# A change to a kernel

A Trainium2 kernel in raw Bass. Each change is traced through the code before it is run; then its result is given, and at the end why.

## The inputs

From the reference program:

~~~python
D_MODEL = 1024
BATCH = 1
SEQ = 256
DEPTH = 2
DEC_BATCH = 8
DEC_SEQ = 1
PAST_LEN = 1024
PAGE_SIZE = 128
N_A_LAYERS = DEPTH // 2
N_B_LAYERS = DEPTH - N_A_LAYERS
A_HEADS = 4
A_INNER = 2 * D_MODEL
A_HEAD_DIM = A_INNER // A_HEADS
A_CONV_W = 4
A_CHUNK = 64
B_HEADS = 16
B_KV_HEADS = 4
B_GROUP = B_HEADS // B_KV_HEADS
B_HEAD_DIM = D_MODEL // B_HEADS
WINDOW = 128
N_BUCKETS = 32
MAX_DISTANCE = 128
P_HEADS = 8
N_KEYS = 128
N_EXPERTS = N_KEYS * N_KEYS
D_KEY = 256
P_TOPK = 16
P_BLOCK = 128
DN_ALPHA = (2 * DEPTH) ** 0.25
DN_BETA = (8 * DEPTH) ** -0.25
LN_EPS = 1e-5
NEG_INF = -1e30
kernel_name = 'yoco_mlstm_swa_sink_peer_step'
~~~

The reference program's inputs, by name, type and shape:

~~~text
x_prompt: float32 [1, 256, 1024]
x_sample: float32 [8, 1, 1024]
state_mlstm_C: float32 [1, 8, 4, 512, 512]
state_mlstm_n: float32 [1, 8, 4, 512]
state_mlstm_m: float32 [1, 8, 4]
state_mlstm_conv: float32 [1, 8, 3, 2048]
cache_k_win: float32 [8, 128, 4, 64]
cache_v_win: float32 [8, 128, 4, 64]
a_w_in: float32 [1, 1024, 4104]
a_b_in: float32 [1, 4104]
a_conv_w: float32 [1, 4, 2048]
a_conv_b: float32 [1, 2048]
a_w_q: float32 [1, 4, 512, 512]
a_w_k: float32 [1, 4, 512, 512]
a_w_v: float32 [1, 4, 512, 512]
a_w_out: float32 [1, 2048, 1024]
kv_w: float32 [1024, 512]
b_w_q: float32 [1, 1024, 1024]
b_w_o: float32 [1, 1024, 1024]
b_sinks: float32 [1, 16]
rel_bias: float32 [32, 16]
ln_mix_g: float32 [2, 1024]
ln_mix_b: float32 [2, 1024]
ln_ffn_g: float32 [2, 1024]
ln_ffn_b: float32 [2, 1024]
peer_w_q: float32 [2, 1024, 2048]
peer_subkeys: float32 [2, 8, 2, 128, 128]
peer_u: float32 [2, 16384, 1024]
peer_v: float32 [2, 16384, 1024]
~~~

## The kernel

This version passes the check below. Parts that the changes do not touch are left out, as marked.

~~~python
from contextlib import ExitStack
import numpy as np
import concourse.bass as bass
from concourse import mybir
F32 = mybir.dt.float32
U32 = mybir.dt.uint32
ALU = mybir.AluOpType
ACT = mybir.ActivationFunctionType
AX = mybir.AxisListType
P = 128
D = 1024
TP = 256
NSM = 8
T = TP + NSM
DC = D // P
INNER = 2048
IC = INNER // P
HA = 4
DH = INNER // HA
HC = DH // P
# ... lines 21 to 23 left out
HB = 16
HD = 64
WINDOW = 128
NB = 32
PH = 8
NK = 128
TOPK = 16
DEPTH = 2
ALPHA = (2 * DEPTH) ** 0.25
# ... lines 33 to 35 left out
RING = 4
XPW = 3 + TP + 4 * NSM
BIASW = 3 * WINDOW
U_IN = 0
U_QKV = U_IN + 2 * IC
U_OUT = U_QKV + 6 * HA
U_PQ = [U_OUT + 2 * DC, 0]
U_U = [U_PQ[0] + 2 * PH, 0]
U_V = [U_U[0] + NK, 0]
U_KV = U_V[0] + NK
U_BQ = U_KV + 4
U_BO = U_BQ + DC
U_PQ[1] = U_BO + DC
U_U[1] = U_PQ[1] + 2 * PH
U_V[1] = U_U[1] + NK
N_UNITS = U_V[1] + NK
PHASES = [("pool", U_IN, U_QKV), ("pe", U_QKV, U_PQ[0]), ("pool", U_PQ[0], U_V[0]), ("dve", U_V[0], U_KV),
          ("pe", U_KV, U_BQ), ("pool", U_BQ, U_BO), ("pe", U_BO, U_PQ[1]), ("pool", U_PQ[1], U_V[1]),
          ("dve", U_V[1], N_UNITS)]
def _before(n, *kinds):
    return sum(max(0, min(n, b) - a) for kind, a, b in PHASES if kind in kinds)
def n_split(n):
    return _before(n, "pool", "dve")
COLS = {}
_at = 0
for _n, _c in (("mix_g", 2 * DC), ("mix_b", 2 * DC), ("ffn_g", 2 * DC), ("ffn_b", 2 * DC), ("eps", 1)):
# ... lines 62 to 66 left out
for _n, _c in (("b_in", 2 * IC), ("conv_w", CONV_W * IC), ("conv_b", IC), ("causal", P), ("fold", NSM)):
# ... lines 68 to 71 left out
_at = 0
for _n, _c in (("ident", P), ("iota", P), ("ones", P)):
    CONSTS[_n] = (_at, _c)
# ... lines 75 to 83 stand in the diff
def build(nc, io):
    with ExitStack() as ctx:
        _build(nc, io, ctx)
def _build(nc, io, ctx):
    def sb(name, shape, dt=F32):
        return ctx.enter_context(nc.sbuf_tensor(name, shape, dt))
    sems = {}
    def sem(name):
        if name not in sems:
            sems[name] = ctx.enter_context(nc.semaphore(name))
        return sems[name]
    f32r = mybir.dt.float32r
    n_big, n_x = NK * T, DC * T
    sizes = [("big", n_big), ("raw", RING * 1024), ("halves", 4096), ("xh", n_x), ("xl", n_x), ("scb", 4096),
             ("top", 528 + 2 * 256 + 2 * 128 + 384 + 768), ("const", NCONST), ("cols", NCOLS)]
# ... lines 99 to 110 left out
    big = area("big")
# ... lines 112 to 115 left out
    xh = rounded("xh", "xh", [P, DC, T])
    xl = rounded("xl", "xl", [P, DC, T])
    wsplit = rounded("wsplit", "scb", [P, 4, 2, T])
    xh_f, xl_f, split_f, wsplit_f = (v[:].bitcast(F32) for v in (xh, xl, split, wsplit))
# ... lines 120 to 122 left out
    def col(name, i):
        return cols[:, COLS[name][0] + i:COLS[name][0] + i + 1]
    ident, iota, ones = cst("ident"), cst("iota"), cst("ones")
# ... lines 126 to 141 left out
    top = area("top")
    carve = carver(top)
    tmp = carve(528)
# ... lines 145 to 156 left out
    pa = ctx.enter_context(nc.psum_tensor("pa", [P, 4, 512], F32))
    pb = ctx.enter_context(nc.psum_tensor("pb", [P, 4, 512], F32))
    carve = carver(big)
    so = carve(IC, T)
# ... lines 161 to 189 left out
    xc = big[:, n_big - IC * T:].rearrange("p (c t) -> p c t", t=T)
# ... lines 191 to 195 left out
    carve = carver(top)
# ... lines 197 to 205 left out
    carve = carver(big)
# ... lines 207 to 212 left out
    bias = carve(HB, 2 * WINDOW)
# ... lines 214 to 216 left out
    ot = carve(DC, T)
# ... lines 218 to 220 left out
    mx = carve(2, 4)
    sx = carve(2, 4)
    dx = carve(2, 4)
# ... lines 224 to 232 stand in the diff
    scores = scb.rearrange("p (a h n) -> p a h n", a=2, n=NK)
    score_of = [scores[:, 0], scores[:, 1], pb[:, :, :].rearrange("p b (h n) -> p (b h) n", n=NK)]
    hot = scb.rearrange("p (s k t n) -> p s k t n", s=2, k=2, t=8)
    landed = [sem(f"unit_landed_{k}") for k in range(RING)]
    units_used = sem("units_used")
    halves_used = sem("halves_used")
    high_done = sem("high_done")
    low_done = {k: sem(f"low_done_{k}") for k in ("pool", "dve")}
# ... lines 241 to 253 stand in the diff
        sp.dma_start(x, io["x"]).then_inc(sem("x_in"), 16)
        for k in range(RING):
            sp.dma_start(ring[:, k, :], io["units"][k]).then_inc(landed[k], 16)
# ... lines 257 to 264 left out
        for kind, a, b in PHASES:
            done = _before(a, kind)
            b = min(b, N_UNITS - RING)
            with sp.Fori(0, (b - a) // RING) as it:
                for k in range(RING):
                    if kind == "pe":
                        sp.wait_ge(units_used, it * RING + (done + k + 1))
                    else:
                        sp.wait_ge(low_done[kind], it * (2 * RING) + 2 * (done + k + 1))
                    sp.dma_start(ring[:, k, :], io["units"][it * RING + (a + RING + k)]).then_inc(landed[k], 16)
    @block.tensor
    def _(pe):
        unit = [0]
        group = [0]
        def mm(out, lhs, rhs, start=True, stop=True):
            return pe.matmul(out, lhs, rhs, start=start, stop=stop)
        def next_unit():
            n = unit[0]
            pe.wait_ge(landed[n % RING], 16 * (n // RING + 1))
            unit[0] += 1
            return ring[:, n % RING, :]
        def next_bank():
            g = group[0]
            if g >= 4:
                pe.wait_ge(evacuated, g - 3)
            group[0] += 1
            return pa[:, g % 4, :]
        def project(src, n_tiles):
            for _ in range(n_tiles):
                w = next_unit()
                out = next_bank()
                for k in range(DC):
                    last = mm(out[:, 0:T], w[:, k * P:(k + 1) * P], src[:, k, :], k == 0, k == DC - 1)
                last.then_inc(units_used, 1)
        def three(out, w_set, w_at, high, low, first, last):
            w = slice(w_at, w_at + P)
# ... lines 301 to 330 stand in the diff
                if a:
                    pe.wait_ge(sem("scores_copied"), 2 * L + a)
                for h in range(2 * PH):
                    last = mm(pb[0:n, h // 4, (h % 4) * NK:(h % 4 + 1) * NK], pq[:, h, t0:t0 + n], skeys[:, h, :])
                last.then_inc(sem("scores_done"), 1)
            base, g0 = unit[0], group[0]
            low0 = 2 * _before(base, "pool")
            assert base % RING == 0 and base == U_U[L]
            def u_unit(it, i):
                pe.wait_ge(evacuated, it * RING + (g0 + i - 3))
                x_tile(pa[:, (g0 + i) % 4, 0:T], "pool", it * (2 * RING) + (low0 + 2 * i + 2), n_split(base) + i)
            with pe.Fori(0, TURN_AT // RING) as it:
# ... lines 343 to 345 left out
            for a, (t0, n) in enumerate(TILES):
                for b, src in enumerate((sel_i, sel_j)):
                    pe.transpose(pb[:, b, t0:t0 + n], src[0:n, a, :], ident[0:n, 0:n])
# ... lines 349 to 351 left out
            for i in range(TURN_AT, SPREAD_AT):
# ... lines 353 to 374 left out
            unit[0] += NK
            group[0] += NK
            pe.wait_ge(sem("gates_applied"), n0 + SETS)
            pe.wait_ge(evacuated, group[0])
            base = unit[0]
            low0 = 2 * _before(base, "dve")
            def y_unit(low_count, w_count, k, first=False, last=False):
                pe.wait_ge(sem("w_low"), w_count)
                for half in range(2):
                    pe.wait_ge(low_done["dve"], low_count - 1 + half)
                    for c in range(4):
                        out = (pa, pb)[half][:, c, 0:T]
                        ins = three(out, 2 * (k % 2) + half, c * P, wsplit[:, k, 0, :], wsplit[:, k, 1, :], first, last)
# ... lines 388 to 396 left out
            unit[0] += NK
# ... lines 398 to 401 left out
            for k in range(DC):
                last = mm(pb[0:HA, g, 0:T], w_gate[:, k, g * HA:(g + 1) * HA], x[:, k, :], k == 0, k == DC - 1)
# ... lines 404 to 411 stand in the diff
            pe.transpose(pb[:, 2, 8 + s * HA:8 + (s + 1) * HA], rows[0:HA, 7, s * P:(s + 1) * P], ident[0:HA, 0:HA])
        pe.transpose(pb[:, 2, 16:20], em_row[0:HA].rearrange("p a b -> p (a b)"), ident[0:HA, 0:HA])
# ... lines 414 to 416 left out
        def head_project(h):
            if h >= 2:
                pe.wait_ge(sem("head_done"), h - 1)
            if h == 0:
                pe.wait_ge(sem("conv_done"), IC)
            for part in range(2):
                for _ in range(2):
                    w = next_unit()
                    for m in range(2):
                        out = next_bank()
# ... lines 427 to 429 left out
                    last.then_inc(units_used, 1)
            if h == 0:
                pe.wait_ge(sem("gate_cols_kept"), 1)
            for u in range(2):
                w = next_unit()
                for k in range(2):
                    kk = 2 * u + k
                    src = xp[:, h * HC + kk, :]
                    rhs = w[:, k * DH:(k + 1) * DH]
                    mm(pb[:, 0, :], src[:, 3:3 + P], rhs, kk == 0, kk == HC - 1)
                    mm(pb[:, 1, :], src[:, 3 + P:3 + TP], rhs, kk == 0, kk == HC - 1)
                    last = mm(pb[0:NSM, 2, :], src[:, TP + 6:XPW:4], rhs, kk == 0, kk == HC - 1)
                last.then_inc(units_used, 1)
        def head_prompt(h):
# ... lines 444 to 459 left out
            mm(pb[:, 3, P:TP], ones[:, 0:P], p1, False, True).then_inc(sem("den_done"), 1)
# ... lines 461 to 506 left out
        for h in range(HA):
            if h:
                pe.wait_ge(sem("head_gated"), h)
            if h + 1 < HA:
                head_project(h + 1)
# ... lines 512 to 529 stand in the diff
            for k in range(4):
                kk = 4 * u + k
                rhs = w[:, k * 256:(k + 1) * 256]
                mm(pb[:, 0, 0:256], x[:, kk, 0:P], rhs, kk == 0, kk == DC - 1)
# ... lines 534 to 540 stand in the diff
        def att_scores(i):
            blk, g4 = groups[i]
            if i >= 2:
                pe.wait_ge(sem("att_scored"), i - 1)
            for e in range(4):
                half, c = e // 2, 2 * g4 + e % 2
                r = slice(half * HD, (half + 1) * HD)
                nk = P * (blk + 1)
                last = mm(pa[:, 2 * (i % 2) + e // 2, (e % 2) * 256:(e % 2) * 256 + nk],
                          qb[r, c, blk * P:(blk + 1) * P], ktb[r, c // 4, 0:nk])
            last.then_inc(sem("att_scores"), 1)
        def att_values(i):
# ... lines 553 to 564 left out
            for e in range(4):
                half, c = e // 2, 2 * g4 + e % 2
                g = 2 * (c // 4) + half
                for s in range(blk + 1):
                    last = mm(pb[half * HD:(half + 1) * HD, 2, (e % 2) * P:(e % 2 + 1) * P],
# ... lines 570 to 587 left out
        for b in range(NSM):
            for G in range(2):
                o = 256 + (b * 2 + G) * 8
# ... lines 591 to 597 stand in the diff
    @block.scalar
    def _(act):
        group = [0]
        chain = [0]
        def link(ins):
            chain[0] += 1
            ins.then_inc(sem("act_chain"), 1)
            act.wait_ge(sem("act_chain"), chain[0])
        def bank(units):
            kind = [k for k, a, b in PHASES if a < units <= b][0]
            if kind == "pe":
                act.wait_ge(units_used, _before(units, "pe"))
            else:
                act.wait_ge(halves_used, 2 * n_split(units))
            group[0] += 1
            return pa[:, (group[0] - 1) % 4, 0:T]
        def high(slot, n, count, landed_count, used_count=None):
            act.wait_ge(landed[slot], landed_count)
            for half in range(2):
                if used_count is not None:
                    act.wait_ge(halves_used, used_count + half)
                nc.scalar.copy(split[:, 2 * (n % 2) + half, 0, :], ring[:, slot, half * 512:(half + 1) * 512]).then_inc(
                    high_done, 1)
        def high_at(u):
            n = n_split(u)
            high(u % RING, n, 0, 16 * (u // RING + 1), 2 * n - 3 if n >= 2 else None)
        def high_loop(it, u):
# ... lines 625 to 638 stand in the diff
                src = bank(U_PQ[L] + h + 1)
                high_at(U_PQ[L] + h + 2)
                nc.scalar.copy(pq[:, h, :], src).then_inc(evacuated, 1)
            for a, (t0, n) in enumerate(TILES[0:2]):
                act.wait_ge(sem("scores_done"), 3 * L + a + 1)
                nc.scalar.copy(score_of[a].rearrange("p h n -> p (h n)"),
                               pb[:, :, :].rearrange("p b n -> p (b n)")).then_inc(sem("scores_copied"), 1)
            g0 = group[0]
# ... lines 647 to 661 stand in the diff
                last = nc.scalar.activation(v, v, ACT.Exp)
            last.then_inc(sem("best_exp"), 1)
            for i in range(EXP_AT, SPREAD_AT):
                u_row(0, i)
            act.wait_ge(sem("choice_kept"), L + 1)
            for k in range(RING):
                u_row(0, SPREAD_AT + k)
            with act.Fori(1, (NK - SPREAD_AT) // RING) as it:
                for k in range(RING):
                    u_row(it, SPREAD_AT + k)
            group[0] += NK
            act.wait_ge(sem("row_gated"), n_r + NK - SPREAD_AT)
            act.wait_ge(sem("gates_applied"), SETS * (L + 1))
            n0 = n_split(U_V[L])
            def w_high(it, i):
                if it is not None:
                    act.wait_ge(halves_used, it * (2 * RING) + 2 * (n0 + i - 3))
                nc.scalar.copy(wsplit[:, i % 4, 0, :], big[:, bass.ds(it * (4 * T) + i * T, T)] if it is not None
                               else w3[:, i, :]).then_inc(sem("w_high"), 1)
# ... lines 681 to 687 left out
                    high_loop(it, U_V[L] + k + 2)
                    w_high(it, k + 2)
            for k in range(2):
# ... lines 691 to 697 stand in the diff
        act.wait_ge(sem("gate_pre"), 1)
        nc.scalar.activation(rows[0:HA, 0, 0:T], pb[0:HA, 0, 0:T], ACT.Identity, bias=b_rows[0:HA, 0:1]).then_inc(
            sem("gate_i"), 1)
        link(nc.scalar.activation(rows[0:HA, 1, 0:T], pb[0:HA, 1, 0:T], ACT.Identity, bias=b_rows[0:HA, 1:2]))
        link(nc.scalar.activation(rows[0:HA, 2, 0:T], rows[0:HA, 1, 0:T], ACT.Abs))
        link(nc.scalar.activation(rows[0:HA, 2, 0:T], rows[0:HA, 2, 0:T], ACT.Exp, scale=-1.0))
        nc.scalar.activation(rows[0:HA, 2, 0:T], rows[0:HA, 2, 0:T], ACT.Ln, bias=1.0).then_inc(sem("gate_soft"), 1)
        act.wait_ge(sem("gate_scanned"), 1)
        nc.scalar.activation(rows[0:HA, 6, 0:T], rows[0:HA, 6, 0:T], ACT.Exp, scale=-1.0)
        nc.scalar.activation(em_row[0:HA], em_row[0:HA], ACT.Exp, scale=-1.0)
        nc.scalar.activation(rows[0:HA, 7, :], rows[0:HA, 7, :], ACT.Exp).then_inc(sem("gate_exps"), 1)
        act.wait_ge(sem("cols_in"), 32)
        def silu(c):
            act.wait_ge(sem("conv_summed"), c + 1)
            acc = conv_acc[:, c % 2, :]
            nc.scalar.activation(xc[:, c, 0:TP], acc[:, 0:TP], ACT.Silu, bias=col_a("conv_b", c))
            nc.scalar.activation(xc[:, c, TP:T], acc[:, TP + 3:XPW - 3:4], ACT.Silu,
                                 bias=col_a("conv_b", c)).then_inc(sem("conv_done"), 1)
        for c in range(IC):
            src = bank(U_IN + c + 1)
            high_at(U_IN + c + 2)
            b = col_a("b_in", c)
            nc.scalar.activation(xp[:, c, 3:3 + TP], src[:, 0:TP], ACT.Identity, bias=b)
            nc.scalar.activation(xp[:, c, TP + 6:XPW:4], src[:, TP:T], ACT.Identity, bias=b).then_inc(evacuated, 1)
            if c:
                silu(c - 1)
        silu(IC - 1)
        for c in range(IC):
            src = bank(U_IN + IC + c + 1)
            if c < IC - 2:
                high_at(U_IN + IC + c + 2)
            nc.scalar.activation(so[:, c, :], src, ACT.Sigmoid, bias=col_a("b_in", IC + c)).then_inc(evacuated, 1)
        def head_keep(h):
# ... lines 731 to 734 left out
            for i, (dst, scale) in enumerate(((qt, 1.0), (kt, DH ** -0.5))):
                for m in range(HC):
                    src = bank(n + 2 * i + m // 2 + 1)
                    nc.scalar.mul(dst[:, h % 2, m, :], src, scale).then_inc(evacuated, 1)
            act.wait_ge(units_used, _before(n + 6, "pe"))
            for s in range(2):
                nc.scalar.copy(vn[:, h % 2, s, :], pb[:, s, :])
            nc.scalar.copy(vs[0:NSM, h % 2, :], pb[0:NSM, 2, :]).then_inc(sem("v_kept"), 1)
        head_keep(0)
        for h in range(HA):
# ... lines 745 to 755 left out
            for c in range(HC):
                act.wait_ge(sem("c_done"), HC * h + c + 1)
                nc.scalar.copy(c_out[:, c, :], pb[:, 2 + c % 2, :]).then_inc(sem("c_kept"), 1)
            act.wait_ge(sem("n_done"), h + 1)
            nc.scalar.copy(n_prompt[:, h, :], pb[:, 0, 0:HC]).then_inc(sem("n_kept"), 1)
            for b in range(NSM):
                n = NSM * h + b
                act.wait_ge(sem(f"state_in_{n % 3}"), 16 * (n // 3 + 1))
                v = cs[:, n % 3].rearrange("p c e -> p (c e)")
# ... lines 765 to 773 stand in the diff
        x_high(1)
        peer(0)
        norm(1)
        x_high(2)
        for c in range(2):
            src = bank(U_KV + c + 1)
            nc.scalar.copy(ktb[:, c, :], src).then_inc(evacuated, 1)
        act.wait_ge(units_used, _before(U_KV + 4, "pe"))
        for s in range(2):
            nc.scalar.copy(vnb[:, s, :], pb[:, s, 0:256])
        nc.scalar.copy(vsb[0:NSM, :], pb[0:NSM, 2, 0:256]).then_inc(sem("vb_kept"), 1)
        high_at(U_BQ)
        high_at(U_BQ + 1)
        for c in range(DC):
            src = bank(U_BQ + c + 1)
            if c < DC - 2:
                high_at(U_BQ + c + 2)
            nc.scalar.copy(qb[:, c, :], src).then_inc(evacuated, 1)
        for i in range(8):
# ... lines 793 to 798 left out
            src = pb[:, 0:2, :].rearrange("p b (e s q) -> p (b e) s q", e=2, s=2)
            nc.scalar.copy(pt[:, i % 2, :, 0:nb, :], src[:, :, 0:nb, :]).then_inc(sem("att_turned_kept"), 1)
# ... lines 801 to 816 stand in the diff
    def _(dve):
        V = nc.vector
        chain = [0]
        def link(ins):
# ... lines 821 to 854 stand in the diff
                dve.wait_ge(high_done, count + half)
                V.tensor_tensor(split[:, 2 * (n % 2) + half, 1, :], ring[:, slot, o],
                                split_f[:, 2 * (n % 2) + half, 0, :], ALU.subtract).then_inc(low_done["dve"], 1)
# ... lines 858 to 869 left out
        def choose(L, a, n):
            if a < 2:
                dve.wait_ge(sem("scores_copied"), 2 * L + a + 1)
            else:
                dve.wait_ge(sem("scores_done"), 3 * L + 3)
            sc = score_of[a][0:n]
            top16([sc[:, h] for h in range(2 * PH)], [top_s[0:n, h] for h in range(2 * PH)],
                  [top_iu[0:n, h] for h in range(2 * PH)], n)
            ts = top_s[0:n].rearrange("p (h two) k -> p h two k", two=2)
            cand = sc.rearrange("p (h two) (b c) -> p h (two b) c", two=2, c=TOPK)
            for h in range(PH):
                last = V.tensor_tensor(cand[:, h], ts[:, h, 0, :].rearrange("p (k o) -> p k o", o=1).to_broadcast(
                    [n, TOPK, TOPK]), ts[:, h, 1:2, :].to_broadcast([n, TOPK, TOPK]), ALU.add)
# ... lines 883 to 886 left out
            top16([flat[:, h] for h in range(PH)], [bs[:, h] for h in range(PH)],
                  [best_u[0:n, h] for h in range(PH)], n)
            i16 = iota[0:n, 0:TOPK].rearrange("p (o k) -> p o k", o=1).to_broadcast([n, TOPK, TOPK])
            tf = top_if[0:n].rearrange("p (h two) k -> p h two k", two=2)
            eq = tmp[0:n, 0:512].rearrange("p (h k r) -> p h k r", h=2, r=TOPK)
            for half, (dst, op, arg) in enumerate(((sel_i, ALU.logical_shift_right, 4), (sel_j, ALU.bitwise_and, 15))):
                link(V.tensor_scalar(rank_u[0:n], best_u[0:n], arg, None, op))
                link(V.tensor_copy(rank_f[0:n], rank_u[0:n]))
                for hq in range(PH // 2):
                    for e in range(2):
                        last = V.tensor_tensor(eq[:, e], rank_f[0:n, 2 * hq + e, :].rearrange(
                            "p (k o) -> p k o", o=1).to_broadcast([n, TOPK, TOPK]), i16, ALU.is_equal)
                    link(last)
                    for e in range(2):
                        last = V.tensor_tensor(eq[:, e], eq[:, e], tf[:, 2 * hq + e, half:half + 1, :].to_broadcast(
                            [n, TOPK, TOPK]), ALU.mult)
                    link(last)
                    link(V.tensor_reduce(dst[0:n, a, 32 * hq:32 * (hq + 1)],
                                         tmp[0:n, 0:512].rearrange("p (k r) -> p k r", r=TOPK), AX.X, ALU.add))
            V.tensor_copy(gsum[0:n, a, :], bs[:, :, 0])
            link(V.engine_nop())
# ... lines 908 to 917 stand in the diff
            link(last)
            for a, (t0, n) in enumerate(TILES):
                last = V.reciprocal(gsum[0:n, a, :], gsum[0:n, a, :])
            link(last)
            for a, (t0, n) in enumerate(TILES):
                last = V.tensor_tensor(best_s[0:n, a], best_s[0:n, a], gsum[0:n, a, :].rearrange(
                    "p (h o) -> p h o", o=1).to_broadcast([n, PH, TOPK]), ALU.mult)
# ... lines 925 to 928 left out
            def one_hots(it, s):
                for t in range(8):
                    c = it * 16 + (8 * s + t)
                    i_col, j_col, g_col = (turned[:, r, bass.ds(c, 1)] for r in range(3))
                    V.tensor_scalar(hot[:, s % 2, 1, t, :], iota, j_col, None, ALU.is_equal)
                    last = V.tensor_scalar(hot[:, s % 2, 0, t, :], iota, i_col, g_col, ALU.is_equal, ALU.mult)
                last.then_inc(sem("hot"), 1)
            def apply(it, s):
                dve.wait_ge(sem("gates_spread"), it * 2 + (n0 + s + 1))
                w = w3[:, :, bass.ds(it * 16 + 8 * s, 8)]
                g = gate_bank(s % 2).rearrange("p b (t i) -> p i (b t)", t=4)
                V.tensor_tensor(w, w, g, ALU.mult).then_inc(sem("gates_applied"), 1)
            def take_row(it, i, sets):
                dve.wait_ge(evacuated, it * RING + (peer_groups[L] - NK + i + 1))
                dve.wait_ge(sem("gates_applied"), sets)
                w = big[:, bass.ds(it * (4 * T) + i * T, T)]
# ... lines 945 to 950 stand in the diff
                dve.wait_ge(evacuated, peer_groups[L] - NK + SPREAD_AT + 2 * s)
                if s:
# ... lines 953 to 956 left out
                for k in range(2):
                    take_row(0, SPREAD_AT + 2 * s + k, n0 + s + 1)
            with dve.Fori(1, SETS // 2) as it:
                for s in range(2):
# ... lines 961 to 964 left out
                    for k in range(2):
                        take_row(it, SPREAD_AT + 2 * s + k, it * 2 + (n0 + s + 1))
            dve.wait_ge(sem("row_gated"), n_r + SPREAD_TO - SPREAD_AT)
# ... lines 968 to 970 left out
            nv = n_split(U_V[L])
# ... lines 972 to 974 left out
            def w_low(it, i):
                dve.wait_ge(sem("w_high"), it * RING + (n_w + i + 1))
                V.tensor_tensor(wsplit[:, i % 4, 1, :], big[:, bass.ds(it * (4 * T) + i * T, T)],
                                wsplit_f[:, i % 4, 0, :], ALU.subtract).then_inc(sem("w_low"), 1)
# ... lines 979 to 984 left out
                    w_low(it, k + 2)
            for k in range(2):
# ... lines 987 to 995 stand in the diff
        V.tensor_copy(rt[0:HB, WINDOW:2 * WINDOW], pb[0:HB, 2, 0:WINDOW]).then_inc(sem("bias_rows_kept"), 1)
        V.memset(qm, 0.0)
# ... lines 998 to 1004 left out
        link(V.scalar_tensor_tensor(r(1), r(1), 0.0, r(2), ALU.min, ALU.subtract))
        link(V.memset(r(5), 1.0))
        link(V.tensor_tensor_scan(r(3, 0, TP), r(5, 0, TP), r(1, 0, TP), 0.0, ALU.mult, ALU.add))
        link(V.tensor_tensor(r(4, 0, TP), r(0, 0, TP), r(3, 0, TP), ALU.subtract))
        link(V.tensor_tensor_scan(r(2, 0, TP), r(5, 0, TP), r(4, 0, TP), 0.0, ALU.mult, ALU.max))
        V.tensor_scalar(r(5, 0, TP), r(2, 0, TP), -1.0, None, ALU.mult)
        V.tensor_tensor(r(6, 0, TP), r(3, 0, TP), r(2, 0, TP), ALU.add)
        V.tensor_scalar(r(7, 0, TP), r(4, 0, TP), r(2, TP - 1, TP), None, ALU.subtract)
        link(V.tensor_tensor(r(3, TP, T), r(1, TP, T), m_in[0:HA, :], ALU.add))
        link(V.tensor_tensor(r(6, TP, T), r(3, TP, T), r(0, TP, T), ALU.max))
        V.tensor_tensor(r(7, TP, T), r(0, TP, T), r(6, TP, T), ALU.subtract)
        V.tensor_copy(em_row[0:HA, :, 0:NSM], R[:, 6:7, TP:T].to_broadcast([HA, 4, NSM]))
        V.tensor_copy(m_out[0:HA, 0:1], r(6, TP - 1, TP))
        V.tensor_copy(m_out[0:HA, 1:1 + NSM], r(6, TP, T)).then_inc(sem("m_kept"), 1)
        V.tensor_tensor(r(7, T, T + NSM), r(3, TP, T), r(6, TP, T), ALU.subtract).then_inc(sem("gate_scanned"), 1)
        dve.wait_ge(sem("cols_in"), 32)
        N = XPW - 3
        for c in range(IC):
            acc = conv_acc[:, c % 2, :]
            dve.wait_ge(evacuated, c + 1)
            if c >= 2:
                dve.wait_ge(sem("conv_done"), c - 1)
            link(V.tensor_scalar(acc, xp[:, c, 3:3 + N], col_a("conv_w", 3 * IC + c), None, ALU.mult))
# ... lines 1028 to 1042 left out
        for h in range(HA):
# ... lines 1044 to 1047 left out
            V.tensor_scalar(p1, pb[:, 3, P:TP], gcol[:, HA + h:HA + h + 1], 0.0, ALU.add, ALU.min).then_inc(
# ... lines 1049 to 1056 left out
            V.tensor_tensor(p1, p1, pb[:, 2, TP:TP + P], ALU.mult).then_inc(sem("weights_t"), 1)
# ... lines 1058 to 1061 left out
            link(V.tensor_tensor(hn, pb[:, 0:2, :].rearrange("p b (c t) -> p (b c) t", t=TP),
                                 den.rearrange("p (o t) -> p o t", o=1).to_broadcast([P, HC, TP]), ALU.mult))
            sov = so[:, h * HC:(h + 1) * HC, 0:TP]
            V.tensor_tensor(sov, sov, hn, ALU.mult).then_inc(sem("num_used"), 1)
# ... lines 1066 to 1069 left out
            ws = sg[:, h, 0:NSM].rearrange("p (o b) -> p o b", o=1).to_broadcast([P, HC, NSM])
            wd = sg[:, h, NSM:2 * NSM].rearrange("p (o b) -> p o b", o=1).to_broadcast([P, HC, NSM])
            V.tensor_tensor(kws, k[:, :, TP:T], ws, ALU.mult)
            for c in range(HC):
                V.tensor_copy(qm[:, c].rearrange("p a b -> p (a b)")[:, 0:NSM * 33 - 32:33], q[:, c, TP:T])
            link(V.tensor_tensor(n_new[:, h], n_in[:, h], wd, ALU.mult))
            link(V.tensor_tensor(n_new[:, h], n_new[:, h], kws, ALU.add))
            for a in range(4):
                last = V.tensor_tensor(qn[:, :, a, 0:NSM], q[:, :, TP:T], n_new[:, h], ALU.mult)
            last.then_inc(sem("sample_ready"), 1)
            for b in range(NSM):
# ... lines 1081 to 1083 left out
                for c in range(HC):
                    st = cs[:, n % 3, c, :]
                    last = V.scalar_tensor_tensor(st, pb[:, 2 + b % 2, :], kws[:, c, b:b + 1], st,
                                                  ALU.mult, ALU.add)
# ... lines 1088 to 1092 left out
            V.tensor_scalar(hs, pb[:, 1, :], den_s[:, 1:2], None, ALU.mult).then_inc(
                sem("h_sample"), 1)
            dve.wait_ge(sem("head_done"), h + 1)
# ... lines 1096 to 1106 stand in the diff
        dve.wait_ge(evacuated, bq_groups)
        link(V.engine_nop())
        pitch = big.ap[0][0]
        for half in range(2):
            rr = slice(half * HD, (half + 1) * HD)
            base = qbd[rr, 0, 0, 2 * half:2 * half + 1]
            for G in range(2):
                dst = bass.AP(base.tensor, base.offset + G * (P + 8),
# ... lines 1115 to 1118 left out
        for i in range(8):
# ... lines 1120 to 1125 left out
            src = pa[:, 2 * (i % 2):2 * (i % 2) + 2, :].rearrange("p b (e k) -> p (b e) k", e=2)[:, :, 0:nk]
            link(V.scalar_tensor_tensor(s4, src, HD ** -0.5, bias[:, 4 * g4:4 * g4 + 4, 2 * P - nk:2 * P],
                                        ALU.mult, ALU.add))
# ... lines 1129 to 1132 left out
            V.tensor_tensor(dn, sk, m, ALU.subtract)
            V.tensor_tensor(s4, s4, m.rearrange("p (e o) -> p e o", o=1).to_broadcast([P, 4, nk]),
                            ALU.subtract).then_inc(sem("att_shifted"), 1)
            dve.wait_ge(sem("att_exp"), i + 1)
            link(V.tensor_reduce(sx[:, i % 2, :], s4, AX.X, ALU.add))
            link(V.tensor_tensor(dn, dn, sx[:, i % 2, :], ALU.add))
            link(V.reciprocal(dn, dn))
            V.tensor_tensor(s4, s4, dn.rearrange("p (e o) -> p e o", o=1).to_broadcast([P, 4, nk]),
                            ALU.mult).then_inc(sem("att_probs"), 1)
            dve.wait_ge(sem("att_out"), i + 1)
            V.tensor_copy(ot[:, 2 * g4:2 * g4 + 2, blk * P:(blk + 1) * P],
                          pb[:, 2, 0:2 * P].rearrange("p (c q) -> p c q", c=2)).then_inc(sem("att_out_kept"), 1)
        dve.wait_ge(sem("att_s_scores"), 1)
        link(V.scalar_tensor_tensor(ss_s, pb[:, 3, 0:WINDOW], HD ** -0.5, bias_s, ALU.mult, ALU.add))
        link(V.tensor_reduce(small_s[:, 0:1], ss_s, AX.X, ALU.max))
        link(V.tensor_tensor(small_s[:, 0:1], small_s[:, 0:1], sink_s, ALU.max))
        V.tensor_tensor(small_s[:, 1:2], sink_s, small_s[:, 0:1], ALU.subtract)
        V.tensor_scalar(ss_s, ss_s, small_s[:, 0:1], None, ALU.subtract).then_inc(sem("att_s_shifted"), 1)
        dve.wait_ge(sem("att_s_exp"), 1)
        link(V.tensor_reduce(small_s[:, 2:3], ss_s, AX.X, ALU.add))
        link(V.tensor_tensor(small_s[:, 2:3], small_s[:, 2:3], small_s[:, 1:2], ALU.add))
        link(V.reciprocal(small_s[:, 3:4], small_s[:, 2:3]))
        V.tensor_scalar(ss_s, ss_s, small_s[:, 3:4], None, ALU.mult).then_inc(sem("att_s_probs"), 1)
        dve.wait_ge(sem("att_s_turned"), 1)
        V.tensor_copy(pt_s, pb[:, 3, 128:256]).then_inc(sem("att_s_kept"), 1)
        dve.wait_ge(sem("att_s_out"), 1)
        for half in range(2):
            rr = slice(half * HD, (half + 1) * HD)
# ... lines 1161 to 1168 stand in the diff
    def _(pool):
        def lows(a, b):
            n0 = n_split(a)
            with pool.Fori(0, (b - a) // RING) as it:
                for k in range(RING):
                    for half in range(2):
                        v, o = 2 * ((n0 + k) % 2) + half, slice(half * 512, (half + 1) * 512)
                        pool.wait_ge(high_done, it * (2 * RING) + (2 * (n0 + k) + half + 1))
                        nc.gpsimd.tensor_tensor(split[:, v, 1, :], ring[:, (a + k) % RING, o], split_f[:, v, 0, :],
                                                ALU.subtract).then_inc(low_done["pool"], 1)
# ... lines 1179 to 1181 left out
        pool.dma_start(io["bias_rows"], rt[0:HB, :].rearrange("p (o w) -> p o w", o=1).to_broadcast(
# ... lines 1183 to 1206 left out
        pool.wait_ge(sem("small_out"), 64)
        pool.wait_ge(sem("c_stored"), 16 * HA)
        for s in range(3):
# ... lines 1210 to 1219 stand in the diff
        br = io["bias_rows"]
        pool.dma_start(bias, bass.AP(br.tensor, br.offset + WINDOW - 1,
                                     [[BIASW - 1, P], [P * BIASW, HB], [1, 2 * WINDOW]])).then_inc(sem("bias_b_in"), 16)
        pool.dma_start(bias_s, bass.AP(br.tensor, br.offset + WINDOW,
                                       [[0, NSM], [P * BIASW, HB], [1, WINDOW]])).then_inc(sem("bias_b_in"), 16)
        sk = io["sinks"]
        pool.dma_start(sink, bass.AP(sk.tensor, sk.offset, [[0, P], [1, HB]])).then_inc(sem("bias_b_in"), 16)
        pool.dma_start(sink_s, bass.AP(sk.tensor, sk.offset, [[0, NSM], [1, HB], [1, 1]])).then_inc(
# ... lines 1228 to 1232 left out
        lows(U_BQ, U_BO)
        pool.wait_ge(sem("window_ready"), 1)
        pool.dma_start(io["k_sample"], kw).then_inc(sem("win_out"), 16)
# ... lines 1236 to 1242 stand in the diff
    return [4 * (2 * (c // 4) + half) + c % 4 for c in range(DC) for half in range(2)]
def _row_order():
    return [_head_order()[2 * (2 * a + c) + half] for a in range(DC // 2) for half in range(2) for c in range(2)]
def _constants():
# ... lines 1247 to 1254 left out
    put("ones", np.ones((P, P), f))
# ... lines 1256 to 1270 left out
def kernel(x_prompt, x_sample, state_mlstm_C, state_mlstm_n, state_mlstm_m, state_mlstm_conv,
# ... lines 1272 to 1281 left out
    units = np.empty((N_UNITS, P, 1024), f)
# ... lines 1283 to 1298 left out
    for L in range(2):
# ... lines 1300 to 1369 left out
~~~

## The check

Each version is built for the chip and then run in the instruction-level simulator with its race detector on. The run must end, and the outputs must be finite and agree with the reference within bounds. A version can fail by a data race, a semaphore race, a deadlock, NaN or inf, wrong values, a read of memory that it has not written, or a refusal by the build. The simulator fills memory that was never written with NaN and refuses most reads of bytes that still belong to an earlier tile. The race detector takes semaphore waits and drains, with what follows from them, as order. Queue order serves between TensorE's matmuls and transposes, except in the row-tile case below; on another engine it does not order a compute instruction's write after an earlier compute instruction's read, whatever the distance. It also counts as data races, when nothing orders them, two engines on one PSUM bank and 32-partition quadrant, reads included; two matmuls from different row tiles of one tiling mode into one bank and quadrant; and two Pool instructions in which different Q7 cores both read or both write the same 16 partitions, the cores being counted from each operand's start partition. A wait on an engine's compute instruction covers its earlier compute instructions. Most reads of SBUF or PSUM bytes last written under another tensor's name are refused, padding included.

## Change 1, to the kernel above

~~~diff
--- before.py
+++ after.py
@@ -75,9 +75,9 @@
     _at += _c
 NCONST = _at
 SETS = T // 8
-EXP_AT = 52
-TURN_AT = 56
-SPREAD_AT = 60
+EXP_AT = 56
+TURN_AT = 60
+SPREAD_AT = 64
 SPREAD_TO = SPREAD_AT + 4 * (SETS // 2)
 assert SETS % 2 == 1 and SPREAD_TO <= NK and all(n % RING == 0 for n in (EXP_AT, TURN_AT, SPREAD_AT, NK))
 TILES = [(0, P), (P, P), (TP, NSM)]
@@ -224,9 +224,9 @@
     ss_s = carve(WINDOW)
     pt_s = carve(P)
     small_s = carve(4)
-    sub, sq, x = (big[:, n_big - k * n_x:n_big - (k - 1) * n_x].rearrange("p (c t) -> p c t", t=T)
-                  for k in (3, 2, 1))
-    rstd = tmp[:, 0:T]
+    sq, x = (big[:, n_big - k * n_x:n_big - (k - 1) * n_x].rearrange("p (c t) -> p c t", t=T) for k in (2, 1))
+    res = top[:, 0:n_x].rearrange("p (c t) -> p c t", t=T)
+    rstd = top[:, n_x:n_x + T]
     w3 = big.rearrange("p (i t) -> p i t", t=T)
     skeys = big[:, (NK - 5 * PH) * T:(NK - 5 * PH) * T + 2 * PH * NK].rearrange("p (h n) -> p h n", n=NK)
     pq = w3[:, NK - 4 * PH:NK - 2 * PH, :]
@@ -241,13 +241,14 @@
     evacuated = sem("bank_evacuated")
     def gate_bank(s):
         return pb[:, 2 * s:2 * s + 2, :]
-    out_groups = 2 * IC + HA * 2 * HC + DC
+    def sum_bank(li, k):
+        return (pa if li % 2 else pb)[:, k, 0:T]
+    out_groups = 2 * IC + HA * 2 * HC
     peer_total = 2 * PH + NK
     peer_groups = [out_groups + peer_total, 0]
     kv_groups = peer_groups[0] + 2
     bq_groups = kv_groups + DC
-    bo_groups = bq_groups + DC
-    peer_groups[1] = bo_groups + peer_total
+    peer_groups[1] = bq_groups + peer_total
     block = ctx.enter_context(nc.Block())
     @block.sync
     def _(sp):
@@ -301,30 +302,47 @@
             mm(out, split[:, w_set, 0, w], high, first, False)
             mm(out, split[:, w_set, 0, w], low, False, False)
             return mm(out, split[:, w_set, 1, w], high, False, last)
-        def x_tile(out, kind, low_count, k):
+        def x_tile(out, kind, low_count, k, x_count=None):
             for half in range(2):
                 pe.wait_ge(low_done[kind], low_count - 1 + half)
                 for c in range(4):
                     kk = 4 * half + c
+                    if x_count is not None:
+                        pe.wait_ge(sem("x_ready"), x_count + kk + 1)
                     last = three(out, 2 * (k % 2) + half, c * P, xh[:, kk, :], xl[:, kk, :], kk == 0, kk == DC - 1)
                 last.then_inc(halves_used, 1)
-        def project_x(n_tiles):
+        def project_x(n_tiles, norms):
             for k in range(n_tiles):
                 out = next_bank()
-                x_tile(out[:, 0:T], "pool", 2 * _before(unit[0] + 1, "pool"), n_split(unit[0]))
+                x_tile(out[:, 0:T], "pool", 2 * _before(unit[0] + 1, "pool"), n_split(unit[0]),
+                       None if k else DC * norms)
                 unit[0] += 1
+        def add_up(li, k):
+            pe.wait_ge(sem("ln_sum"), DC * li + k + 1)
+            return mm(sum_bank(li, 0), ones, x[:, k, :], k == 0, k == DC - 1)
+        def project_back(li, src, n_units):
+            pe.wait_ge(evacuated, group[0])
+            for m in range(DC):
+                if m >= 4:
+                    pe.wait_ge(sem("ln_sum"), DC * li + m - 3)
+                for u in range(n_units):
+                    w = next_unit()
+                    for k in range(DC):
+                        last = mm(pa[:, m % 4, 0:T], w[:, k * P:(k + 1) * P], src[:, u * DC + k, :],
+                                  u == 0 and k == 0, u == n_units - 1 and k == DC - 1)
+                    last.then_inc(units_used, 1)
+                if m >= 2:
+                    add_up(li, m - 2)
         def norm(li):
-            pe.wait_ge(sem("ln_sum"), li + 1)
+            for k in range(0 if li % 2 else DC - 2, DC):
+                last = add_up(li, k)
+            last.then_inc(sem("ln_mean"), 1)
             for k in range(DC):
-                last = mm(pb[:, 0, 0:T], ones, x[:, k, :], k == 0, k == DC - 1)
-            last.then_inc(sem("ln_mean"), 1)
-            pe.wait_ge(sem("ln_square"), li + 1)
-            for k in range(DC):
-                last = mm(pb[:, 1, 0:T], ones, sq[:, k, :], k == 0, k == DC - 1)
+                pe.wait_ge(sem("ln_square"), DC * li + k + 1)
+                last = mm(sum_bank(li, 1), ones, sq[:, k, :], k == 0, k == DC - 1)
             last.then_inc(sem("ln_var"), 1)
         def peer(L):
-            pe.wait_ge(sem("x_ready"), 2 * L + 2)
-            project_x(2 * PH)
+            project_x(2 * PH, 2 * L + 1)
             pe.wait_ge(sem("skeys_in"), 16 * (L + 1))
             pe.wait_ge(evacuated, group[0])
             for a, (t0, n) in enumerate(TILES):
@@ -404,8 +422,7 @@
         last.then_inc(sem("gate_pre"), 1)
         pe.wait_ge(sem("bias_in"), 32)
         mm(pb[0:HB, 2, 0:WINDOW], relb[0:NB, :], onehot[0:NB, :]).then_inc(sem("bias_rows"), 1)
-        pe.wait_ge(sem("x_ready"), 1)
-        project_x(2 * IC)
+        project_x(2 * IC, 0)
         pe.wait_ge(sem("gate_exps"), 1)
         for s in range(2):
             pe.transpose(pb[:, 2, s * HA:(s + 1) * HA], rows[0:HA, 4, s * P:(s + 1) * P], ident[0:HA, 0:HA])
@@ -512,18 +529,11 @@
             head_prompt(h)
             head_sample(h)
         pe.wait_ge(sem("head_gated"), HA)
-        for m in range(DC):
-            out = next_bank()
-            for half in range(2):
-                w = next_unit()
-                for k in range(DC):
-                    last = mm(out[:, 0:T], w[:, k * P:(k + 1) * P], so[:, half * DC + k, :],
-                              half == 0 and k == 0, half == 1 and k == DC - 1)
-                last.then_inc(units_used, 1)
+        project_back(0, so, 2)
         norm(0)
         peer(0)
         norm(1)
-        pe.wait_ge(sem("x_ready"), 3)
+        pe.wait_ge(sem("x_full"), 2 * DC)
         project(x, 2)
         for u in range(2):
             w = next_unit()
@@ -534,7 +544,7 @@
                 mm(pb[:, 1, 0:256], x[:, kk, P:TP], rhs, kk == 0, kk == DC - 1)
                 last = mm(pb[0:NSM, 2, 0:256], x[:, kk, TP:T], rhs, kk == 0, kk == DC - 1)
             last.then_inc(units_used, 1)
-        project_x(DC)
+        project_x(DC, 2)
         pe.wait_ge(evacuated, group[0])
         pe.wait_ge(sem("vb_kept"), 1)
         groups = [(blk, g4) for blk in range(2) for g4 in range(4)]
@@ -591,7 +601,7 @@
                 last = mm(pb[:, 3, o:o + 8], vw[:, b, G * P:(G + 1) * P], pt_s[:, b * 16 + G * 8:b * 16 + G * 8 + 8])
         last.then_inc(sem("att_s_out"), 1)
         pe.wait_ge(sem("ot_ready"), 1)
-        project(ot, DC)
+        project_back(2, ot, 1)
         norm(2)
         peer(1)
         norm(3)
@@ -625,14 +635,17 @@
             n = n_split(u)
             high(u % RING, n, 0, it * 16 + 16 * (u // RING + 1), it * (2 * RING) + (2 * n - 3))
         def norm(li):
-            act.wait_ge(sem("ln_centred"), li + 1)
-            nc.scalar.activation(sq, x, ACT.Square).then_inc(sem("ln_square"), 1)
+            for c in range(DC):
+                act.wait_ge(sem("ln_centred"), DC * li + c + 1)
+                nc.scalar.activation(sq[:, c, :], x[:, c, :], ACT.Square).then_inc(sem("ln_square"), 1)
             act.wait_ge(sem("ln_var"), li + 1)
-            nc.scalar.activation(rstd, pb[:, 1, 0:T], ACT.Sqrt, bias=col("eps", 0), scale=1.0 / D).then_inc(
+            nc.scalar.activation(rstd, sum_bank(li, 1), ACT.Sqrt, bias=col("eps", 0), scale=1.0 / D).then_inc(
                 sem("ln_std"), 1)
         def x_high(n):
-            act.wait_ge(sem("x_full"), n)
-            nc.scalar.copy(xh[:, :, :], x).then_inc(sem("x_high"), 1)
+            for c in range(DC):
+                if n:
+                    act.wait_ge(sem("x_full"), DC * (n - 1) + c + 1)
+                nc.scalar.copy(xh[:, c, :], x[:, c, :]).then_inc(sem("x_high"), 1)
         def peer(L):
             act.wait_ge(sem("skeys_in"), 16 * (L + 1))
             for h in range(2 * PH):
@@ -647,15 +660,19 @@
             def u_row(it, i):
                 high_loop(it, U_U[L] + i + 2)
                 if i >= SPREAD_AT:
-                    if not (L == 0 and isinstance(it, int) and i < SPREAD_AT + RING):
+                    if L or i >= SPREAD_AT + RING or not isinstance(it, int):
                         act.wait_ge(sem("row_gated"), it * RING + (n_r + i - SPREAD_AT - 3))
                 act.wait_ge(halves_used, it * (2 * RING) + 2 * n_split(U_U[L] + i + 1))
                 out = gelu[:, i % RING, :] if i >= SPREAD_AT else big[:, bass.ds(it * (4 * T) + i * T, T)]
                 nc.scalar.activation(out, pa[:, (g0 + i) % 4, 0:T], ACT.Gelu).then_inc(evacuated, 1)
             n_r = (NK - SPREAD_AT) * L
+            act.wait_ge(sem("scores_done"), 3 * L + 3)
+            ones_t = ones[:, 0:T // 3].rearrange("p (o n) -> p o n", o=1).to_broadcast([P, 3, T // 3])
             with act.Fori(0, EXP_AT // RING) as it:
                 for k in range(RING):
                     u_row(it, k)
+                    row = big[:, bass.ds(it * (4 * T) + (SPREAD_AT + k) * T, T)]
+                    nc.scalar.copy(row.rearrange("p (o n) -> p o n", o=3), ones_t).then_inc(sem("ones_written"), 1)
             act.wait_ge(sem("best_shifted"), L + 1)
             for a, (t0, n) in enumerate(TILES):
                 v = best_s[0:n, a].rearrange("p h k -> p (h k)")
@@ -691,7 +708,7 @@
                 high_at(U_V[L] + NK - RING + k + 2)
                 w_high(NK // RING - 1, k + 2)
         act.wait_ge(sem("x_in"), 16)
-        nc.scalar.copy(xh[:, :, :], x).then_inc(sem("x_high"), 1)
+        x_high(0)
         high_at(U_IN)
         high_at(U_IN + 1)
         act.wait_ge(sem("gate_in"), 80)
@@ -765,9 +782,6 @@
                 nc.scalar.mul(v, v, sg[:, h, NSM + b:NSM + b + 1]).then_inc(sem("state_decayed"), 1)
             act.wait_ge(sem("den_s_done"), h + 1)
             nc.scalar.activation(den_s[:, 0:1], pb[:, 0, 4:5], ACT.Abs).then_inc(sem("den_s_kept"), 1)
-        for m in range(DC):
-            src = bank(U_OUT + 2 * (m + 1))
-            nc.scalar.copy(sub[:, m, :], src).then_inc(evacuated, 1)
         norm(0)
         high_at(U_PQ[0])
         high_at(U_PQ[0] + 1)
@@ -801,16 +815,13 @@
         act.wait_ge(sem("att_s_shifted"), 1)
         nc.scalar.activation(ss_s, ss_s, ACT.Exp)
         nc.scalar.activation(small_s[:, 1:2], small_s[:, 1:2], ACT.Exp).then_inc(sem("att_s_exp"), 1)
-        for m in range(DC):
-            src = bank(U_BO + m + 1)
-            nc.scalar.copy(sub[:, m, :], src).then_inc(evacuated, 1)
         norm(2)
         high_at(U_PQ[1])
         high_at(U_PQ[1] + 1)
         x_high(3)
         peer(1)
         norm(3)
-        act.wait_ge(sem("x_full"), 4)
+        act.wait_ge(sem("x_full"), 4 * DC)
         act.dma_start(io["y"], x).then_inc(sem("y_out"), 16)
         act.wait_ge(sem("y_out"), 16)
     @block.vector
@@ -821,34 +832,40 @@
             chain[0] += 1
             ins.then_inc(sem("dve_chain"), 1)
             dve.wait_ge(sem("dve_chain"), chain[0])
-        def norm(li, gn, bn, L):
-            if li % 2 == 0:
-                link(V.scalar_tensor_tensor(x, xh_f, ALPHA, sub, ALU.mult, ALU.add))
-            else:
-                for b, bank in enumerate((pa, pb)):
-                    last = V.scalar_tensor_tensor(x[:, 4 * b:4 * b + 4, :], xh_f[:, 4 * b:4 * b + 4, :], ALPHA,
-                                                  bank[:, :, 0:T], ALU.mult, ALU.add)
-                link(last)
-            V.scalar_tensor_tensor(x, xl_f, ALPHA, x, ALU.mult, ALU.add).then_inc(sem("ln_sum"), 1)
-            dve.wait_ge(sem("ln_sum"), li + 1)
+        def residual():
+            link(V.tensor_scalar(res, xh_f, ALPHA, None, ALU.mult))
+            link(V.scalar_tensor_tensor(res, xl_f, ALPHA, res, ALU.mult, ALU.add))
+        def norm(li, gn, bn, L, units=None):
+            for c in range(DC):
+                if units is not None:
+                    dve.wait_ge(units_used, _before(units[0] + units[1] * (c + 1), "pe"))
+                out = pa[:, c % 4, 0:T] if units is not None or c < 4 else pb[:, c % 4, 0:T]
+                V.tensor_tensor(x[:, c, :], out, res[:, c, :], ALU.add).then_inc(sem("ln_sum"), 1)
+            dve.wait_ge(sem("ln_sum"), DC * (li + 1))
             dve.wait_ge(sem("ln_mean"), li + 1)
-            V.scalar_tensor_tensor(x, pb[:, 0:1, 0:T].to_broadcast([P, DC, T]), -1.0 / D, x, ALU.mult,
-                                   ALU.add).then_inc(sem("ln_centred"), 1)
-            dve.wait_ge(sem("ln_centred"), li + 1)
+            for c in range(DC):
+                V.scalar_tensor_tensor(x[:, c, :], sum_bank(li, 0), -1.0 / D, x[:, c, :], ALU.mult,
+                                       ALU.add).then_inc(sem("ln_centred"), 1)
+            dve.wait_ge(sem("ln_centred"), DC * (li + 1))
             dve.wait_ge(sem("ln_std"), li + 1)
             link(V.reciprocal(rstd, rstd))
-            link(V.tensor_tensor(x, x, rstd.rearrange("p (o t) -> p o t", o=1).to_broadcast([P, DC, T]), ALU.mult))
+            def scale(c):
+                V.tensor_tensor(x[:, c, :], x[:, c, :], rstd, ALU.mult).then_inc(sem("ln_scaled"), 1)
+            scale(0)
             for c in range(DC):
-                last = V.tensor_scalar(x[:, c, :], x[:, c, :], col(gn, L * DC + c), col(bn, L * DC + c),
-                                       ALU.mult, ALU.add)
-            last.then_inc(sem("x_full"), 1)
-            dve.wait_ge(sem("x_full"), li + 1)
+                if c + 1 < DC:
+                    scale(c + 1)
+                dve.wait_ge(sem("ln_scaled"), DC * li + c + 1)
+                V.tensor_scalar(x[:, c, :], x[:, c, :], col(gn, L * DC + c), col(bn, L * DC + c),
+                                ALU.mult, ALU.add).then_inc(sem("x_full"), 1)
+            dve.wait_ge(sem("x_full"), DC * (li + 1))
             if li < 3:
-                x_low(li + 2)
+                x_low(li + 1)
         def x_low(n):
-            dve.wait_ge(sem("x_high"), n)
-            V.tensor_tensor(xl[:, :, :], x, xh_f, ALU.subtract).then_inc(sem("x_ready"), 1)
-            dve.wait_ge(sem("x_ready"), n)
+            for c in range(DC):
+                dve.wait_ge(sem("x_high"), DC * n + c + 1)
+                V.tensor_tensor(xl[:, c, :], x[:, c, :], xh_f[:, c, :], ALU.subtract).then_inc(sem("x_ready"), 1)
+            dve.wait_ge(sem("x_ready"), DC * (n + 1))
         def low(slot, n, count):
             for half in range(2):
                 o = slice(half * 512, (half + 1) * 512)
@@ -908,10 +925,11 @@
             link(V.tensor_tensor(bs, bs, gsum[0:n, a, :].rearrange("p (h o) -> p h o", o=1).to_broadcast(
                 [n, PH, TOPK]), ALU.subtract))
         def peer(L):
+            dve.wait_ge(sem("scores_done"), 3 * L + 3)
+            V.memset(w3[:, SPREAD_AT + EXP_AT:, :], 1.0)
             for a in (2, 0, 1):
                 choose(L, a, TILES[a][1])
             V.engine_nop().then_inc(sem("best_shifted"), 1)
-            V.memset(w3[:, SPREAD_AT:, :], 1.0)
             dve.wait_ge(sem("best_exp"), L + 1)
             for a, (t0, n) in enumerate(TILES):
                 last = V.tensor_reduce(gsum[0:n, a, :], best_s[0:n, a], AX.X, ALU.add)
@@ -945,6 +963,7 @@
                 V.tensor_tensor(w, w, gelu[:, i % RING, :], ALU.mult).then_inc(sem("row_gated"), 1)
             n0 = SETS * L
             n_r = (NK - SPREAD_AT) * L
+            dve.wait_ge(sem("ones_written"), EXP_AT * (L + 1))
             one_hots(0, 0)
             one_hots(0, 1)
             for s in range(2):
@@ -987,9 +1006,10 @@
                 u = nv + NK - RING + k + 2
                 low((U_V[L] + k + 2) % RING, u, 2 * u + 1)
                 w_low(NK // RING - 1, k + 2)
+            residual()
             dve.wait_ge(halves_used, 2 * (nv + NK))
         dve.wait_ge(sem("x_in"), 16)
-        x_low(1)
+        x_low(0)
         V.memset(em_row[0:HA], 0.0)
         link(V.memset(rt[0:HB, :], NEG))
         dve.wait_ge(sem("bias_rows"), 1)
@@ -1096,11 +1116,12 @@
             sov = so[:, h * HC:(h + 1) * HC, TP:T]
             V.tensor_tensor(sov, sov, pb[:, 0, 8:8 + HC * NSM].rearrange("p (c b) -> p c b", b=NSM),
                             ALU.mult).then_inc(sem("head_gated"), 1)
-        dve.wait_ge(evacuated, out_groups)
-        norm(0, "mix_g", "mix_b", 0)
+        residual()
+        norm(0, "mix_g", "mix_b", 0, (U_OUT, 2))
         peer(0)
         norm(1, "ffn_g", "ffn_b", 0)
         V.memset(qbd, 0.0)
+        residual()
         dve.wait_ge(evacuated, kv_groups)
         dve.wait_ge(sem("kw_in"), 16)
         V.tensor_copy(kw[:, :, :, WINDOW - 1], ktb[:, :, TP:T]).then_inc(sem("window_ready"), 1)
@@ -1161,8 +1182,7 @@
             src = pb[rr, 3, 256:256 + NSM * 16].rearrange("p (b a h c) -> p a c b h", b=NSM, h=2, c=2)
             last = V.tensor_copy(ot[rr, :, TP:T].rearrange("p (a c) b -> p a c b", c=2), src[:, :, :, :, half])
         last.then_inc(sem("ot_ready"), 1)
-        dve.wait_ge(evacuated, bo_groups)
-        norm(2, "mix_g", "mix_b", 1)
+        norm(2, "mix_g", "mix_b", 1, (U_BO, 1))
         peer(1)
         norm(3, "ffn_g", "ffn_b", 1)
     @block.gpsimd
@@ -1210,10 +1230,10 @@
             pool.wait_ge(sem(f"state_out_{s}"), 16 * ((NSM * HA - s + 2) // 3))
         def load_skeys(L):
             pool.dma_start(skeys, io["skeys"][L]).then_inc(sem("skeys_in"), 16)
-        pool.wait_ge(sem("ln_sum"), 1)
+        pool.wait_ge(sem("ln_sum"), DC)
         load_skeys(0)
         lows(U_PQ[0], U_V[0])
-        pool.wait_ge(sem("ln_sum"), 2)
+        pool.wait_ge(sem("ln_sum"), 2 * DC)
         pool.dma_start(kw[:, :, :, 0:WINDOW - 1], io["kw_in"]).then_inc(sem("kw_in"), 16)
         pool.dma_start(vw[0:WINDOW - 1], io["vw_in"]).then_inc(sem("vw_in"), 16)
         pool.wait_ge(sem("bias_stored"), 16)
@@ -1236,7 +1256,7 @@
         pool.wait_ge(sem("vw_in"), 32)
         pool.dma_start(io["v_sample"], vw).then_inc(sem("win_out"), 16)
         pool.wait_ge(sem("win_out"), 64)
-        pool.wait_ge(sem("ln_sum"), 3)
+        pool.wait_ge(sem("ln_sum"), 3 * DC)
         load_skeys(1)
         lows(U_PQ[1], U_V[1])
 def _head_order():
~~~

### Trace

1. Hunks in order.
- Constants: EXP_AT/TURN_AT/SPREAD_AT go 52/56/60 to 56/60/64.
- Views: `sub` goes; `res = top[:, 0:n_x]`, `rstd = top[:, n_x:n_x + T]`.
- `sum_bank` takes pa for odd li and pb for even; `out_groups` loses DC, `bo_groups` goes.
- PE: per-chunk `x_ready` waits, `add_up`, `project_back`, `norm`.
- ACT: per-chunk `norm` and `x_high`, ones written inside the U loop, sub copies gone.
- DVE: `residual`, per-chunk `norm` and `x_low`, memset cut to rows from 120, `ones_written` wait.
- Pool: `ln_sum` waits scaled by DC.

2. Constants. SETS = 33, so SPREAD_TO = 64 + 4*16 = 128 = NK and the assert holds (`<=`). All four values divide by 4. PE Fori has 15 trips, ACT's first loop 14. The ACT spread loop `Fori(1, 16)` covers rows 68..127. DVE takes two rows per set for 32 sets, which is 64 rows, and then waits `n_r + 64`. Any tail over rows SPREAD_TO..NK is now empty; its lines (353-374, 968-970) are left out.

3. Does `top` hold both views? n_x = 8*264 = 2112, rstd ends at 2376, and top is 528+512+256+384+768 = 2448 words. They fit and do not overlap.

4. Ones by ACT. Trip `it`, k writes row 4*it + 64 + k: trip 0 gives 64..67, trip 7 gives 92..95, trip 13 gives 116..119. The DVE memset starts at SPREAD_AT+EXP_AT = 120, so rows 64..127 are each covered once. The source is 88 columns of the 128 in `ones`, repeated 3 times = 264 words, matching T. Gelu in that loop writes rows 0..55, disjoint.

5. Who still reads rows 64..127 then? skeys is rows 88..95 and pq rows 96..111, both read by the score matmuls. ACT waits `scores_done 3L+3` first, the last of the three score groups. sq (112..119) was read by PE before `ln_var`, which ACT awaited. x (120..127) was read by `x_high` and `x_low` ahead of `x_ready`, hence ahead of the scores, and the memset waits for scores too. Older big tenants with DMAs in flight: Pool waits `state_out`, `small_out`, `c_stored` (L=0) or `win_out` (L=1) before `load_skeys`, and ACT waits `skeys_in`. Can the new wait hang? The third score group needs `scores_copied 2L+2`, which ACT posts earlier. No cycle.

6. Use of the ones. `ones_written` reaches 56 in peer(0) and 112 in peer(1), exactly EXP_AT*(L+1). DVE waits for it before any `apply` or `take_row`. The `row_gated` guard rewrite is the negation of the old condition: it skips only L=0, integer it, i < 68.

7. Group counts. Input gives 32, heads 4*8 = 32, so out_groups = 64. `project_back` advances no group on PE, and ACT's removed copies advanced it by 8, so both stay at 64. peer_groups[0] = 208, kv 210, bq 218, peer_groups[1] = 362. `pe.wait_ge(evacuated, group[0])` asks 64, then 218: both are reached.

8. `project_back(0)`. At m=0..3 PE fills pa banks 0..3. At m=4 it waits ln_sum 1, posted once DVE has read bank 0; at m=7 it waits ln_sum 4, bank 3. DVE waits units_used for units up to U_OUT+2*(c+1), the end of tile c. At m=2 `add_up` waits ln_sum 1, which needs tile 0 only; at m=7 it adds chunk 5. `norm(0)` adds chunks 6 and 7. No cycle. pb bank 0 last held head results, read by DVE before `head_gated`, which PE awaited at HA. For li=2, U_BO with one unit per tile gives the same order, and `ot_ready` covers the earlier attention reads of pa and pb.

9. Odd norms: do sums land on unread y banks? DVE reads pa 0..3, then pb 0..3. `add_up(1,0)` waits ln_sum 9, posted by the read of pa bank 0, and then writes that bank. DVE is at banks 1 and up. Bank 1 is written only after `ln_square`, which follows `ln_centred`, which follows all ln_sum. The Trainium skill's PSUM page makes collisions a matter of bank and quadrant; centring reads bank 0 while PE writes bank 1, so they differ. `project(x, 2)` reuses pa banks 0 and 1 after `x_full 16`, past both the DVE and ACT reads.

10. Per-chunk semaphores. x_high(n) waits x_full 8(n-1)+c+1, and x_low(n) waits x_high 8n+c+1. project_x with norms = 0, 1, 2, 3 waits x_ready 8*norms+kk+1 on its first tile, which covers every chunk. `scale(c+1)` and the affine on c touch different chunks; ln_scaled 8li+c+1 orders the in-place pair. ACT's Square reads of x end before ln_std, which DVE awaits before scaling. Each counter has one incrementing engine.

11. Does xh survive until `residual`? x_high rewrites xh[c] only after x_full, which DVE posts after residual. The residual in peer reads xh/xl while PE also only reads. Its writes to top follow the `row_gated` wait, which covers the earlier DVE reads of gates, `turned` and gelu; ACT's exp is covered by `best_exp`, and the PE transposes by the `gates_spread` waits.

12. New x writes during projection: rows 120..127. At norm(0) `so` is rows 0..15 and xc's readers are done with the heads. At norm(2) PE still reads `ot`, carved from the start of big. Visible attention pieces (bias 4096, ot 2112, kw and vw 2048 each) are far below word 31680, though the full carve is left out.

13. What else lives in top? The carve at lines 197-205 is left out. residual() after the heads writes top before Pool's `small_out` wait is known to be done, so a head output stored from top would race. The residual before the KV phase must survive attention until norm(2), so any attention tensor in top would corrupt it. The printed attention carves (bias, ot, mx, sx, dx, ss_s, pt_s, small_s) follow `carver(big)`. No printed line puts a conflicting tensor in top, so neither suspicion becomes a finding. DVE's own head reads before residual are covered by the `head_done` wait.

14. Pool: `ln_sum` 8, 16 and 24 equal the old 1, 2 and 3, meaning all chunks of that norm are added.

15. Weighing. Counts, banks and chunk orders close. The riskiest new access is `res` in top, live across attention and written right after the last head; the `head_done` wait closes the engine side, while the DMA side rests on unseen layout. The empty tail at SPREAD_TO = NK is second. The forecast is that the version will pass.

Verdict before the run: it passes the check (chance of passing: 72 in 100).

### Result

The version passed the check.

## Why change 1 passed

A near version failed with a data race:

~~~text
PsumBankConflict: PSUM bank conflict (core 0): PE WRITE(pb) and the earlier DVE READ(pb) both use PSUM bank 4, partitions 0-31, and nothing orders them: the earlier instruction is DVE instruction #1939 and engine PE is only synchronized with DVE instructions through #1935.
Prior Instruction I-9537 : DVE TensorTensor out=[dt.float32@big_49_set+32736:[[33792, 128], [1, 264]]] in=[dt.float32@pb_set:[[2048, 128], [1, 264]], dt.float32@top_58_set+1056:[[2448, 128], [1, 264]]] op=AluOpType.add  update:S[ln_sum]++1
[cut]
~~~

From that version to this one:

~~~diff
--- before.py
+++ after.py
@@ -242,4 +242,6 @@
     def gate_bank(s):
         return pb[:, 2 * s:2 * s + 2, :]
+    def sum_bank(li, k):
+        return (pa if li % 2 else pb)[:, k, 0:T]
     out_groups = 2 * IC + HA * 2 * HC
     peer_total = 2 * PH + NK
@@ -318,5 +320,5 @@
         def add_up(li, k):
             pe.wait_ge(sem("ln_sum"), DC * li + k + 1)
-            return mm(pb[:, 0, 0:T], ones, x[:, k, :], k == 0, k == DC - 1)
+            return mm(sum_bank(li, 0), ones, x[:, k, :], k == 0, k == DC - 1)
         def project_back(li, src, n_units):
             pe.wait_ge(evacuated, group[0])
@@ -338,5 +340,5 @@
             for k in range(DC):
                 pe.wait_ge(sem("ln_square"), DC * li + k + 1)
-                last = mm(pb[:, 1, 0:T], ones, sq[:, k, :], k == 0, k == DC - 1)
+                last = mm(sum_bank(li, 1), ones, sq[:, k, :], k == 0, k == DC - 1)
             last.then_inc(sem("ln_var"), 1)
         def peer(L):
@@ -638,5 +640,5 @@
                 nc.scalar.activation(sq[:, c, :], x[:, c, :], ACT.Square).then_inc(sem("ln_square"), 1)
             act.wait_ge(sem("ln_var"), li + 1)
-            nc.scalar.activation(rstd, pb[:, 1, 0:T], ACT.Sqrt, bias=col("eps", 0), scale=1.0 / D).then_inc(
+            nc.scalar.activation(rstd, sum_bank(li, 1), ACT.Sqrt, bias=col("eps", 0), scale=1.0 / D).then_inc(
                 sem("ln_std"), 1)
         def x_high(n):
@@ -843,5 +845,5 @@
             dve.wait_ge(sem("ln_mean"), li + 1)
             for c in range(DC):
-                V.scalar_tensor_tensor(x[:, c, :], pb[:, 0, 0:T], -1.0 / D, x[:, c, :], ALU.mult,
+                V.scalar_tensor_tensor(x[:, c, :], sum_bank(li, 0), -1.0 / D, x[:, c, :], ALU.mult,
                                        ALU.add).then_inc(sem("ln_centred"), 1)
             dve.wait_ge(sem("ln_centred"), DC * (li + 1))
~~~

The weak spot is the odd norms, where the projection output still sits in both PSUM tensors. DVE reads `pa` banks 0-3 for c = 0-3, then `pb` banks 0-3 for c = 4-7.

PE's `add_up(li, k)` waits only `DC * li + k + 1`, so its first write, with k = 0, is ordered after the c = 0 read alone. `sum_bank` sends the odd-norm sum to `pa` bank 0, exactly the bank that read released. Bank 1 gets its variance only after `ln_square`, which follows `ln_centred`, which follows every `ln_sum`. Even norms take their output from `pa` only, so their sums use `pb`.

The near version wrote `pb[:, 0, 0:T]` in every norm. Its message names the c = 4 read: the `top` offset 1056 is 4 * 264, and 32736 is 31680 + 1056. PE was synchronized through DVE #1935, four instructions before #1939, which fits the c = 0 read. The message does not say which `add_up` wrote; the k = 0 one of an odd norm is likely.

The rule comes from the message and from the Trainium skill's PSUM page: two engines on one bank and quadrant need an order. In the near version the matmul could also overwrite output not yet read; its values are not shown.

On a chip. No chip run of this version is shown, and a pass in the simulator leaves that open.

The trace in hindsight. The forecast was right. Step 9 decided it: it asked whether odd sums land on unread banks and matched `ln_sum` 9 to `pa` bank 0. Step 8 did the same for the even norms. One phrase in step 6 is wrong: the `row_gated` guard is not the negation of the old condition but the same condition with the `not` distributed, and the skipped case that the step goes on to name is right. Step 12 rested on left-out lines for the full attention carve and for the sizes of kw and vw; step 13 rested on the left-out carve of `top`. The pass settles, for the simulator, both doubts about `res`: no head output DMA from `top` races with it, and attention does not overwrite it. It also settles the empty tail at SPREAD_TO = NK. Step 15 ranked `res` as riskiest, while the near run broke at the sum bank.

To carry over. When a reduction on PE is started chunk by chunk while another engine is still draining matmul outputs, check that the bank it writes is one whose drain the awaited count already covers, separately for each caller that lays its outputs out differently.
